# A change to a kernel

A Trainium2 kernel in Tile. Each change is traced through the code before it is run; then its result is given, and at the end why.

## The inputs

From the reference program:

~~~python
D_MODEL = 1024
BATCH = 1
SEQ = 2048
DEPTH = 1
GRID_W = 64
CTX_LEN = 256
N_MIXERS = 4
N_MOD = 6
EPS = 1e-6
FFN_HIDDEN = -(-8 * D_MODEL // (3 * 256)) * 256
GLA_HEADS = 4
GLA_QK = D_MODEL // 2
GLA_VD = D_MODEL
GLA_DK = GLA_QK // GLA_HEADS
GLA_DV = GLA_VD // GLA_HEADS
GLA_RANK = 16
GLA_GATE_NORM = 16.0
GLA_CHUNK = 64
GLA_IN = 2 * GLA_QK + GLA_VD + D_MODEL + 2 * GLA_RANK
HY_SHORT = 3
HY_BANDS = 16
HY_EMB = 1 + 2 * HY_BANDS
HY_FILTER_DIM = 64
HY_DECAY_TARGET = 1e-2
HY_FAST_DECAY = 0.3
HY_SLOW_DECAY = 1.5
ML_HEADS = 4
ML_INNER = 2 * D_MODEL
ML_DH = ML_INNER // ML_HEADS
ML_BLOCK = 4
ML_NBLOCKS = ML_INNER // ML_BLOCK
ML_CONV = 3
ML_CHUNK = 64
S5_GROUP = 16
S5_GROUPS = D_MODEL // S5_GROUP
S5_STATE = 64
S5_DT_MIN = 1e-3
S5_DT_MAX = 1e-1
N_GLA = (DEPTH + 3) // N_MIXERS
N_HY = (DEPTH + 2) // N_MIXERS
N_ML = (DEPTH + 1) // N_MIXERS
N_S5 = DEPTH // N_MIXERS
kernel_name = 'hybrid_gla_hyena_mlstm_s5_trunk'
~~~

The reference program's inputs, by name, type and shape:

~~~text
x: float32 [1, 2048, 1024]
c: float32 [1, 1024]
ctx: float32 [1, 256, 1024]
c_ctx: float32 [1024]
mod_w: float32 [1, 1024, 6144]
mod_b: float32 [1, 6144]
norm_g: float32 [1, 4, 1024]
ffn_w_in: float32 [1, 1024, 5632]
ffn_w_out: float32 [1, 2816, 1024]
gla_w_in: float32 [1, 1024, 3104]
gla_w_gate: float32 [1, 2, 16, 512]
gla_b_gate: float32 [1, 2, 512]
gla_norm_g: float32 [1, 256]
gla_w_out: float32 [1, 1024, 1024]
hy_w_in: float32 [0, 1024, 3072]
hy_conv_w: float32 [0, 3, 3072]
hy_conv_b: float32 [0, 3072]
hy_f_w1: float32 [0, 33, 64]
hy_f_b1: float32 [0, 64]
hy_f_w2: float32 [0, 64, 64]
hy_f_b2: float32 [0, 64]
hy_f_w3: float32 [0, 64, 2048]
hy_f_freq: float32 [0, 64]
hy_f_bias: float32 [0, 1024]
hy_w_out: float32 [0, 1024, 1024]
ml_w_in: float32 [0, 1024, 4096]
ml_conv_w: float32 [0, 3, 2048]
ml_conv_b: float32 [0, 2048]
ml_w_q: float32 [0, 512, 4, 4]
ml_w_k: float32 [0, 512, 4, 4]
ml_w_v: float32 [0, 512, 4, 4]
ml_w_gates: float32 [0, 2, 6144, 8]
ml_b_gates: float32 [0, 2, 8]
ml_norm_g: float32 [0, 2048]
ml_skip: float32 [0, 2048]
ml_w_out: float32 [0, 2048, 1024]
s5_lam_re: float32 [0, 2, 64, 64]
s5_lam_im: float32 [0, 2, 64, 64]
s5_log_dt: float32 [0, 2, 64]
s5_b_re: float32 [0, 64, 64, 16]
s5_b_im: float32 [0, 64, 64, 16]
s5_c_re: float32 [0, 64, 16, 64]
s5_c_im: float32 [0, 64, 16, 64]
s5_d: float32 [0, 1024]
s5_w_glu: float32 [0, 1024, 2048]
~~~

## The kernel

This version passes the check below. Parts that the changes do not touch are left out, as marked.

~~~python
from contextlib import ExitStack
import concourse.bass as bass
from concourse import mybir
from concourse.masks import make_identity
from concourse._compat import with_exitstack
F32 = mybir.dt.float32
F32R = mybir.dt.float32r
I32 = mybir.dt.int32
AF = mybir.ActivationFunctionType
ALU = mybir.AluOpType
PSUM = bass.MemoryType.PSUM
DRAM = bass.MemoryType.DRAM
D = 1024
S = 2048
SC = 256
F = 2816
H = 4
DK = 128
DV = 256
EPS = 1e-6
KT = D // 128
GT = 512
NG = S // GT
NC_ = S // 128
FT = F // 128
NFP = FT // 2
# ... lines 27 to 33 stand in the diff
    cst = ctx.enter_context(tc.tile_pool(name="cst", bufs=1))
    dram = ctx.enter_context(tc.tile_pool(name="dram", bufs=1, space=DRAM))
# ... lines 36 to 42 stand in the diff
    l1_d = [dram.tile([128, D], F32, name=f"l1_d{c}") for c in range(NC_)]
    op_d = [dram.tile([128, D], F32, name=f"op_d{c}") for c in range(NC_)]
    ub_d = [dram.tile([128, D], F32, name=f"ub_d{c}") for c in range(NC_)]
    qb_d = [dram.tile([128, H, 128], F32, name=f"qb_d{c}") for c in range(NC_)]
    ident = cst.tile([128, 128], F32, name="ident")
    make_identity(nc, ident)
    col = cst.tile([128, 100], F32, name="col")
    sync.dma_start(out=col, in_=cols)
    ones = cst.tile([128, 128], F32, name="ones")
    nc.gpsimd.memset(ones, 1.0)
    nhalf = cst.tile([128, 4], F32, name="nhalf")
    nc.gpsimd.memset(nhalf, -0.5)
    mcol = cst.tile([128, 3, 3, KT], F32, name="mcol")
    A_d = [dram.tile([1, D], F32, name=f"A_d{j}") for j in range(2)]
    lnDb = cst.tile([128, NC_ + 2, H, 2], F32, name="lnDb")
    fb = cst.tile([128, NC_, H], F32, name="fb")
    pT = ExitStack()
    tbp = pT.enter_context(tc.tile_pool(name="tbp", bufs=1))
    Tb = tbp.tile([128, H, DV], F32, name="Tb")
    def split(src, hi, lo, e_hi="act"):
        if e_hi == "act":
            nc.scalar.copy(out=hi, in_=src)
        else:
            nc.vector.tensor_copy(out=hi, in_=src)
        nc.vector.tensor_sub(out=lo, in0=src, in1=hi.bitcast(F32))
    def rstd_of(pool, ss, n, width, tag):
        m = pool.tile([128, n], F32, name="m" + tag, tag="m" + tag, bufs=3)
        nc.gpsimd.tensor_scalar(out=m, in0=ss, scalar1=1.0 / width, scalar2=EPS, op0=ALU.mult, op1=ALU.add)
        rs = pool.tile([128, n], F32, name="r" + tag, tag="r" + tag, bufs=3)
        nc.gpsimd.tensor_tensor(out=rs, in0=m, in1=nhalf[:, 0:n], op=ALU.pow)
        return rs
    def mm3(ps, ahi, alo, bhi, blo, start, stop):
        nc.tensor.matmul(out=ps, lhsT=ahi, rhs=bhi, start=start, stop=False)
        nc.tensor.matmul(out=ps, lhsT=ahi, rhs=blo, start=False, stop=False)
        nc.tensor.matmul(out=ps, lhsT=alo, rhs=bhi, start=False, stop=stop)
    def norm_tile(pool, src, rtag):
# ... lines 79 to 81 left out
        rs = rstd_of(pool, ss, 1, float(D), rtag)
        nc.vector.tensor_scalar_mul(out=junk, in0=src, scalar1=rs[:, 0:1])
        return junk
    def transp_mod(psp, ptag, nb, xhs, k, dst, sc, sh):
        n = len(xhs)
        tp = psp.tile([128, 512], F32, name="tp", tag=ptag, bufs=nb)
        for t in range(n):
            nc.tensor.transpose(out=tp[:, 128 * t:128 * t + 128], in_=xhs[t][:, 128 * k:128 * k + 128], identity=ident)
        nc.scalar.activation(out=dst, in_=tp[:, 0:128 * n], func=AF.Identity, scale=sc, bias=sh)
    p1 = ExitStack()
    p1t = ExitStack()
    hk = p1t.enter_context(tc.tile_pool(name="hk", bufs=2, side="right"))
    wp = p1t.enter_context(tc.tile_pool(name="wp", bufs=2, side="right"))
    c1 = p1.enter_context(tc.tile_pool(name="c1", bufs=1))
    hp = p1.enter_context(tc.tile_pool(name="hp", bufs=2))
    def norm_rows(src, nt):
        xhs = []
        for t in range(nt):
            xt = hp.tile([128, D], F32, name="xt", tag="xt", bufs=2)
            sync.dma_start(out=xt, in_=src[128 * t:128 * t + 128, :])
            xhs.append(norm_tile(hp, xt, "a"))
        return xhs
# ... lines 104 to 111 left out
    with tc.tile_pool(name="pro", bufs=1) as pro, tc.tile_pool(name="prop", bufs=1, space=PSUM) as prop:
        pm = [prop.tile([128, 512], F32, name=f"pm{n}") for n in range(3)]
        macc = [pro.tile([128, 512], F32, name=f"macc{a}") for a in range(2)]
        for k in range(KT):
# ... lines 116 to 121 left out
            for a in range(2):
                if k == 0:
                    nc.vector.tensor_scalar_mul(out=macc[a], in0=mw[:, 1536:2048], scalar1=silu[:, a, 0:1])
                else:
                    nc.vector.scalar_tensor_tensor(out=macc[a], in0=mw[:, 1536:2048], scalar=silu[:, a, k:k + 1], in1=macc[a],
                                                   op0=ALU.mult, op1=ALU.add)
            if k == 4:
                xh_ctx = norm_rows(cx, SC // 128)
        mrow = pro.tile([2, 1536], F32, name="mrow")
        for n in range(3):
            nc.scalar.copy(out=mrow[:, 512 * n:512 * n + 512], in_=pm[n][0:2, :])
        pmc = prop.tile([128, 16, 2], F32, name="pmc")
        pmd = prop.tile([128, 2, 4, 2], F32, name="pmd")
        for n in range(12):
            nc.tensor.transpose(out=pmc[:, n, :], in_=mrow[:, 128 * n:128 * n + 128], identity=ident[0:2, 0:2])
        for a in range(2):
            for n in range(4):
                nc.tensor.matmul(out=pmd[:, a, n, :], lhsT=macc[a][:, 128 * n:128 * n + 128], rhs=ones[:, 0:2], start=True, stop=True)
        for a in range(2):
            nc.vector.tensor_add(out=mcol[:, a, 0, :], in0=pmc[:, 0:8, a], in1=col[:, 16:24])
            nc.vector.tensor_add(out=mcol[:, a, 1, 0:4], in0=pmc[:, 8:12, a], in1=col[:, 24:28])
            nc.vector.tensor_add(out=mcol[:, a, 1, 4:8], in0=pmd[:, a, :, 0], in1=col[:, 28:32])
            nc.vector.scalar_tensor_tensor(out=mcol[:, a, 1, :], in0=mcol[:, a, 1, :], scalar=1.0, in1=col[:, 64:72],
                                           op0=ALU.add, op1=ALU.mult)
    gp = p1.enter_context(tc.tile_pool(name="gp", bufs=1, reuse_waits="tile"))
    ps1 = p1t.enter_context(tc.tile_pool(name="ps1", bufs=1, space=PSUM, reuse_waits="tile"))
    psg = p1.enter_context(tc.tile_pool(name="psg", bufs=1, space=PSUM, reuse_waits="tile", side="right"))
    mask = [c1.tile([128, 128], I32, name=f"mask{z}") for z in range(2)]
    rst = c1.tile([128, 4, 129], F32, name="rst")
    gcs = c1.tile([128, 4, 129], F32, name="gcs")
    nc.gpsimd.memset(rst, 1.0)
# ... lines 153 to 163 stand in the diff
        for z in range(2):
            nc.vector.tensor_copy(out=mask[z], in_=ctf[:, 128 * z:128 * z + 128])
        for z in range(2):
            t1 = hp.tile([128, D], F32, name="t1", tag="xt", bufs=2)
            sync.dma_start(out=t1[:, 0:512], in_=wgate[z])
            nc.vector.tensor_copy(out=wg[z], in_=t1[:, 0:512])
            nc.vector.tensor_sub(out=t1[:, 0:512], in0=t1[:, 0:512], in1=wg[z].bitcast(F32))
            nc.vector.tensor_scalar_mul(out=t1[:, 0:512], in0=t1[:, 0:512], scalar1=col[:, 99:100])
            nc.vector.scalar_tensor_tensor(out=wg[z], in0=wg[z].bitcast(F32), scalar=col[:, 98:99], in1=t1[:, 0:512],
                                           op0=ALU.mult, op1=ALU.add)
    def make_h(xhs, nt, a):
        hi = [hk.tile([128, GT], F32R, name="hhi", tag="hhi", bufs=10) for k in range(KT)]
        lo = [hk.tile([128, GT], F32R, name="hlo", tag="hlo", bufs=10) for k in range(KT)]
# ... lines 177 to 205 stand in the diff
    def evac(dst, src):
        ev[0] += 1
        if ev[0] % 2:
            nc.scalar.copy(out=dst, in_=src)
# ... lines 210 to 276 stand in the diff
        return psg.tile(shape, F32, name=name, tag="ga", bufs=4)
    def gates(g, cp, z):
        d = pairs.setdefault((g, cp), {})
        if z in d:
            return
        i = 1 if g == NG else g % 2
        gc = NC_ if g == NG else 4 * g + 2 * cp
# ... lines 284 to 287 left out
        for hh in range(2):
            pre = gtile([128, 2, 256], "pre")
            for h2 in range(2):
                h = 2 * hh + h2
                nc.tensor.matmul(out=pre[:, h2, :], lhsT=wg[z][:, 128 * h:128 * h + 128],
                                 rhs=glrS[i][:, 256 * cp:256 * cp + 256], start=True, stop=True)
# ... lines 294 to 296 left out
            nc.scalar.activation(out=ab, in_=ab, func=AF.Exp, scale=-1.0)
            nc.scalar.activation(out=ab, in_=ab, func=AF.Ln, bias=1.0)
            nc.vector.scalar_tensor_tensor(out=gcs[:, :, 1:129], in0=pre, scalar=0.0, in1=ab,
                                           op0=ALU.min, op1=ALU.subtract)
            nc.vector.tensor_tensor_scan(out=flat(cs[:, 4 * hh:4 * hh + 4, :]), data0=flat(rst), data1=flat(gcs),
                                         initial=0.0, op0=ALU.mult, op1=ALU.add)
        mid = gp.tile([128, 2 * H, 1], F32, name="mid", tag="mid", bufs=2)
        nc.vector.tensor_scalar_mul(out=mid, in0=cs[:, :, 64:65], scalar1=1.0 / 16)
        nc.vector.scalar_tensor_tensor(out=cs, in0=cs, scalar=1.0 / 16, in1=mid.to_broadcast([128, 2 * H, 129]),
                                       op0=ALU.mult, op1=ALU.subtract)
# ... lines 307 to 315 left out
    def gla_stages(g, i, c, first):
        is_ctx = g == NG
        gc = (NC_ + c) if is_ctx else 4 * g + c
# ... lines 319 to 340 left out
        def s1():
            e["ks"], e["qs"] = [], []
            for z in range(2):
# ... lines 344 to 346 left out
                B, sg = e["cs"][z][:, :, 1 - z:129 - z], (1.0, -1.0)[z]
# ... lines 348 to 371 left out
        def s2():
# ... lines 373 to 377 left out
                        nc.tensor.matmul(out=sc[:, h, :], lhsT=e["ks"][z][:, h, :], rhs=e["qs"][z][:, h, :], start=True, stop=True)
# ... lines 379 to 386 left out
                    nc.tensor.transpose(out=kt[:, h, :], in_=e["ks"][z][:, h, :], identity=ident)
# ... lines 388 to 391 left out
            if not is_ctx:
# ... lines 393 to 396 left out
                e["ts"] = gp.tile([128, H, DV], F32, name="ts", tag="ts", bufs=1)
                for h in range(H):
                    nc.scalar.activation(out=e["ts"][:, h, :], in_=Tf[:, h, :], func=AF.Copy, scale=e["fz"][:, h:h + 1])
        def s3():
            vhi, vlo = e["vhi"], e["vlo"]
            for z in range(2):
# ... lines 403 to 407 left out
                for hh in range(2):
# ... lines 409 to 414 left out
                    if z == 0:
# ... lines 416 to 418 left out
                            nc.vector.tensor_add(out=Tf[:, hs, :], in0=e["ts"][:, hs, :], in1=U)
                        else:
                            for h2 in range(2):
                                h = 2 * hh + h2
                                nc.vector.scalar_tensor_tensor(out=Tf[:, h, :], in0=Tf[:, h, :], scalar=e["fz"][:, h:h + 1],
                                                               in1=U[:, h2, :], op0=ALU.mult, op1=ALU.add)
                    elif is_ctx and c == 0:
                        nc.scalar.copy(out=Tb[:, hs, :], in_=U)
                    elif is_ctx:
                        nc.scalar.copy(out=ub[:, hs, :], in_=U)
                    else:
                        for h2 in range(2):
                            h = 2 * hh + h2
                            nc.scalar.activation(out=ub[:, h, :], in_=U[:, h2, :], func=AF.Copy, scale=fb[:, gc - 1, h:h + 1])
                if z == 1:
                    if is_ctx and c == 1:
                        fx = gp.tile([128, H], F32, name="fx", tag="fx", bufs=1)
                        nc.vector.tensor_add(out=fx, in0=lnDb[:, NC_ + 1, :, 1], in1=lnDb[:, NC_, :, 0])
                        nc.scalar.activation(out=fx, in_=fx, func=AF.Exp)
                        for h in range(H):
                            nc.vector.scalar_tensor_tensor(out=Tb[:, h, :], in0=ub[:, h, :], scalar=fx[:, h:h + 1],
                                                           in1=Tb[:, h, :], op0=ALU.mult, op1=ALU.add)
                    elif not is_ctx:
                        st.dma_start(out=ub_d[gc], in_=ub.rearrange("p h v -> p (h v)"))
            if is_ctx:
                return
            osb = gp.tile([128, H, DV], F32, name="osb", tag="osb", bufs=1)
            for hh in range(2):
                o = gtile([128, 2, DV], "o")
                for h2 in range(2):
                    h = 2 * hh + h2
                    vs = slice(DV * h, DV * h + DV)
                    mm3(o[:, h2, :], e["phi"][:, h, :], e["plo"][:, h, :], vhi[:, vs], vlo[:, vs], True, False)
                    nc.tensor.matmul(out=o[:, h2, :], lhsT=e["qs"][0][:, h, :], rhs=e["ts"][:, h, :], start=False, stop=True)
                nc.scalar.copy(out=osb[:, 2 * hh:2 * hh + 2, :], in_=o)
# ... lines 454 to 479 stand in the diff
        st8 = {}
        def accum(sg, k0):
            if k0 == 0:
                st8[sg] = mp.tile([128, D], F32, name="acc", tag="acc", bufs=1)
            acc = st8[sg]
            for k in range(k0, k0 + 1):
                mw = mp.tile([128, D], F32, name="xt", tag="xt", bufs=2)
                sync.dma_start(out=mw, in_=modw[128 * k:128 * k + 128, D * sg:D * sg + D])
                if k == 0:
                    nc.vector.tensor_scalar_mul(out=acc, in0=mw, scalar1=silu[:, 0, 0:1])
                else:
                    nc.vector.scalar_tensor_tensor(out=acc, in0=mw, scalar=silu[:, 0, k:k + 1], in1=acc,
                                                   op0=ALU.mult, op1=ALU.add)
        def finish(sg):
            acc = st8[sg]
            if sg in (2, 5):
                j = 0 if sg == 2 else 1
# ... lines 497 to 503 stand in the diff
                sync.dma_start(out=b2, in_=rows[2 * j + 1:2 * j + 2, :].to_broadcast([128, D]))
# ... lines 505 to 511 stand in the diff
                if sg == 4:
                    nc.vector.scalar_tensor_tensor(out=mcol[:, 2, 1, :], in0=mcol[:, 2, 1, :], scalar=1.0,
                                                   in1=col[:, 80:88], op0=ALU.add, op1=ALU.mult)
        for sg in (2, 3, 4, 5):
            for k0 in range(KT):
                us.append(lambda sg=sg, k0=k0: accum(sg, k0))
            us.append(lambda sg=sg: finish(sg))
        return us
    h = make_h(xh_ctx, SC // 128, 1)
    pu = proj_units(NG, h, SC)
# ... lines 522 to 527 stand in the diff
    stages = []
    for c in range(2):
        stages += gla_stages(NG, 1, c, c == 0)
    gaps = (2, 2, 1, 1)
    LAST_AT = 12
    mu = []
    for g in range(NG):
        h = hn[0]
        pu = proj_units(g, h, GT)
        nq = 16
        extra = {}
        xh_n = []
        if g + 1 < NG:
            for t in range(4):
                extra[17 + t] = lambda t=t: xh_n.extend(norm_rows(x[GT * (g + 1) + 128 * t:GT * (g + 1) + 128 * t + 128, :], 1))
        if g == 1:
            mu = mod_units()
        wait = 0
        is_last = g == NG - 1
        if is_last:
            tail = pu[-3:]
            pu = pu[:-3]
        for i, u in enumerate(pu):
            u()
            if not is_last and i + 1 == nq:
                for c in range(4):
                    stages += gla_stages(g, g % 2, c, False)
            if i in extra:
                extra[i]()
            if mu and i >= 1:
                mu.pop(0)()
            if is_last:
                if i + 1 >= LAST_AT:
                    while stages:
                        stages.pop(0)()
                    for f in slots.get(i + 1 - LAST_AT, ()):
                        f()
                elif stages:
                    stages.pop(0)()
            else:
                wait -= 1
                if stages and wait <= 0:
                    ph = (len(stages) - 1) % 4
                    stages.pop(0)()
                    wait = gaps[3 - ph]
            if g == NG - 2 and i + 1 == len(pu):
                slots = {}
                for c in range(4):
                    for z, f in enumerate(gla_stages(g + 1, (g + 1) % 2, c, False)):
                        slots.setdefault(2 * c + z, []).append(f)
        if g + 1 < NG:
            hn[0] = make_h(xh_n, 4, 0)
    p1.close()
    last_exp = last["exp"]
    p2 = ExitStack()
    p2t = ExitStack()
    sp = p2.enter_context(tc.tile_pool(name="sp", bufs=2, reuse_waits="tile"))
    c2 = p2.enter_context(tc.tile_pool(name="c2", bufs=1, reuse_waits="tile"))
    ps2 = p2t.enter_context(tc.tile_pool(name="ps2", bufs=1, space=PSUM, reuse_waits="tile", side="right"))
    wo = {}
    def load_wo(ks, pool, spool):
        for k in ks:
            wo[k] = [pool.tile([128, D], F32R, name=f"wo_{n}{k}") for n in ("hi", "lo")]
# ... lines 591 to 610 stand in the diff
                sync.dma_start(out=ub.rearrange("p h v -> p (h v)"), in_=ub_d[gc])
            qb = sp.tile([128, H, 128], F32, name="qb2", tag="qb2", bufs=3)
            sync.dma_start(out=qb, in_=qb_d[gc])
# ... lines 614 to 621 stand in the diff
                    nc.scalar.activation(out=E[0][:, h, :], in_=Tb[:, h, :], func=AF.Copy, scale=fb[:, gc, h:h + 1])
            e["q"], e["s"] = qb, E[0]
            if gc:
                nxt = sp.tile([128, H, DV], F32, name="E", tag="E", bufs=3)
                for h in range(H):
                    nc.vector.scalar_tensor_tensor(out=nxt[:, h, :], in0=E[0][:, h, :], scalar=fb[:, gc - 1, h:h + 1],
                                                   in1=ub[:, h, :], op0=ALU.mult, op1=ALU.add)
                E[0] = nxt
        def b1():
            op = e["op"]
            ss = sp.tile([128, H], F32, name="ssh", tag="ssh", bufs=3)
            on = sp.tile([128, H, DV], F32, name="on", tag="on", bufs=2)
            for hh in range(2):
                o = ps2.tile([128, 2, DV], F32, name="o2", tag="pa", bufs=4)
                for h2 in range(2):
                    h = 2 * hh + h2
                    nc.tensor.matmul(out=o[:, h2, :], lhsT=e["q"][:, h, :], rhs=e["s"][:, h, :], start=True, stop=True)
                hs = slice(2 * hh, 2 * hh + 2)
                nc.vector.tensor_add(out=op[:, hs, :], in0=o, in1=op[:, hs, :])
                for h2 in range(2):
                    h = 2 * hh + h2
# ... lines 643 to 671 stand in the diff
                e["y"] = sq.tile([128, D], F32, name="y2", tag="y2", bufs=2)
                e["ss2"] = sq.tile([128, 2], F32, name="ss2", tag="ss2", bufs=2)
                e["py"] = []
            ns = slice(512 * n, 512 * n + 512)
            py = ps2y.tile([128, 512], F32, name="py", tag="py", bufs=4)
            for k in range(KT):
                mm3(py, ohi[:, k, :], olo[:, k, :], wo[k][0][:, ns], wo[k][1][:, ns], k == 0, k == KT - 1)
            nc.scalar.activation(out=e["y"][:, ns], in_=py, func=AF.Square, accum_out=e["ss2"][:, n:n + 1])
            e["py"].append(py)
        def b4(xhs):
            y, ss2, pys = e["y"], e["ss2"], e["py"]
            xt = sq.tile([128, D], F32, name="xt2", tag="xt2", bufs=2)
            sync.dma_start(out=xt, in_=x[128 * gc:128 * gc + 128, :])
            sst = sq.tile([128, 1], F32, name="sst", tag="sst", bufs=2)
            nc.gpsimd.tensor_tensor(out=sst, in0=ss2[:, 0:1], in1=ss2[:, 1:2], op=ALU.add)
            rs = rstd_of(sq, sst, 1, float(D), "y")
            for n in range(2):
                ns = slice(512 * n, 512 * n + 512)
                nc.vector.scalar_tensor_tensor(out=y[:, ns], in0=pys[n], scalar=rs[:, 0:1], in1=A2[:, ns],
                                               op0=ALU.mult, op1=ALU.mult)
# ... lines 692 to 698 stand in the diff
        def hmod(k):
            hf = sq.tile([128, GT], F32, name="hf2", tag="hf2", bufs=4)
            transp_mod(ps2, "pa", 4, xhs, k, hf, mcol[:, 2, 1, k:k + 1], mcol[:, 2, 0, k:k + 1])
            return hf
        def first(k):
            st.dma_start(out=Td[P1 if k < 4 else P2][k % 4], in_=hmod(k))
        def second(k):
            eng = nc.gpsimd if g else nc.vector
            bl = sq.tile([128, D], F32, name="bl", tag="xt2", bufs=2)
            b11, b21 = bl[:, 0:GT], bl[:, GT:D]
# ... lines 709 to 711 left out
            st.dma_start(out=Td[P3][k], in_=b22)
            def comb(i, out, x, y):
                eng.tensor_tensor(out=out, in0=x, in1=y, op=ALU.subtract)
                st.dma_start(out=Td[i][k], in_=out)
            comb(P5, b11, b12, b11)
            comb(P7, b12, b22, b12)
            t2 = sq.tile([128, GT], F32, name="t2", tag="hf2", bufs=4)
            comb(P6, t2, b22, b11)
            comb(P4, b21, b21, t2)
        if n1:
            return [lambda k=k: first(k) for k in range(KT)]
        return [lambda k=k: second(k) for k in range(4)]
    order = list(range(NC_ - 1, -1, -1))
    bk = [back(gc) for gc in order]
    with tc.issue_after(last_exp):
# ... lines 727 to 744 stand in the diff
    c2b = p2.enter_context(tc.tile_pool(name="c2b", bufs=1, reuse_waits="tile", side="right"))
    ps2y = p2.enter_context(tc.tile_pool(name="ps2y", bufs=1, space=PSUM, reuse_waits="tile"))
# ... lines 747 to 753 stand in the diff
        bk[i][3](0)
        if i + 1 < NC_:
            bk[i + 1][2]()
        if i + 2 < NC_:
            bk[i + 2][1]()
        bk[i][3](1)
        if i + 3 < NC_:
            bk[i + 3][0]()
        for _ in range(3 if gc // 4 % 2 == 0 else 2):
            if pend:
                pend.pop(0)()
        bk[i][4](xhs[gc // 4])
        if gc % 4 == 0:
            pend += h2_units(gc // 4, xhs[gc // 4][::-1])
# ... lines 768 to 780 left out
    def load_T(p, i):
        pool = hL if i in (P1, P2, P6) else hR
        t = pool.tile([128, 4, 2, GT], F32R, name=f"T{i}", tag=f"T{i}", bufs=1)
        for k in range(4):
            raw = t[:, k, 1, :].bitcast(F32)
# ... lines 786 to 807 left out
    class Feat:
# ... lines 809 to 836 left out
        def product(self, i):
            src = self.block(i)
# ... lines 839 to 854 left out
            for k in range(4):
                ks = slice(128 * k, 128 * k + 128)
# ... lines 857 to 916 left out
    rA = p4.enter_context(tc.tile_pool(name="rA", bufs=1, reuse_waits="tile"))
    y4 = p4.enter_context(tc.tile_pool(name="y4", bufs=1, reuse_waits="tile"))
    rC = p4.enter_context(tc.tile_pool(name="rC", bufs=1, reuse_waits="tile"))
    ps4 = {"W": p4.enter_context(tc.tile_pool(name="ps4", bufs=1, space=PSUM, reuse_waits="tile")),
           "X": p4.enter_context(tc.tile_pool(name="ps4x", bufs=1, space=PSUM, reuse_waits="tile", side="right"))}
    count = {"ar": 0, "wr": 0}
    def slot(tag):
        i = count[tag] % 14
        count[tag] += 1
        pool, sfx, nb = (rA, "", 5) if i < 5 else (rC, "2", 9)
# ... lines 927 to 929 left out
    def ring(tag, src):
        t = slot(tag)
        raw = t[:, 1, :].bitcast(F32)
        sync.dma_start(out=raw, in_=src)
        nc.scalar.copy(out=t[:, 0, :], in_=raw)
        nc.vector.tensor_sub(out=t[:, 1, :], in0=raw, in1=t[:, 0, :].bitcast(F32))
        return t
    def w2_block(i, fp):
        if i not in (P1, P2, P3):
            return ring("wr", W_d[i][fp])
        half, nn = {P1: (0, 0), P2: (1, 0), P3: (1, 1)}[i]
        raw = rA.tile([128, 512], F32, name="wraw", tag="wraw", bufs=4)
        sync.dma_start(out=raw, in_=w2[fp + NFP * half, :, 512 * nn:512 * nn + 512])
        t = slot("wr")
        nc.scalar.copy(out=t[:, 0, :], in_=raw)
# ... lines 945 to 952 left out
    def finish(y, ss, gc):
        l1 = y4.tile([128, D], F32, name="l14", tag="l14", bufs=2)
        sync.dma_start(out=l1, in_=l1_d[gc])
        nc.gpsimd.tensor_tensor(out=ss[:, 2:3], in0=ss[:, 0:1], in1=ss[:, 1:2], op=ALU.add)
        rs = rstd_of(y4, ss[:, 2:3], 1, float(D), "z")
        nc.vector.scalar_tensor_tensor(out=y, in0=y, scalar=rs[:, 0:1], in1=l1, op0=ALU.mult, op1=ALU.add)
        st.dma_start(out=out[128 * gc:128 * gc + 128, :], in_=y)
    def out_group(p, tx, tw, last):
        lo, hi = slice(0, 512), slice(512, 1024)
# ... lines 962 to 967 left out
        for i in CHAIN:
# ... lines 969 to 976 left out
            def post(j):
# ... lines 978 to 984 left out
                elif i == P6:
                    nc.scalar.copy(out=y1[j][:, lo], in_=ps)
                elif i == P7:
                    nc.scalar.copy(out=y1[j][:, hi], in_=ps)
                elif i == P5:
                    nc.vector.tensor_add(out=y1[j][:, hi], in0=y1[j][:, hi], in1=ps)
                    square(y1[j], 1, s1[j], y1[j][:, hi])
                    scale5(y1[j], 1, y1[j][:, hi])
                elif i == P4:
                    nc.vector.tensor_add(out=y1[j][:, lo], in0=y1[j][:, lo], in1=ps)
                    square(y1[j], 0, s1[j], y1[j][:, lo])
                    scale5(y1[j], 0, y1[j][:, lo])
                    finish(y1[j], s1[j], 4 * (2 * p) + j)
                else:
                    square(y0[j], 1, s0[j], ps)
                    scale5(y0[j], 1, ps)
                    finish(y0[j], s0[j], 4 * (2 * p + 1) + j)
# ... lines 1002 to 1008 left out
                for fp in range(NFP):
                    a, w = ring("ar", S_d[p][i][fp]), w2_block(i, fp)
                    for j in range(4):
                        mm(j, fp, a, w)
                        if fp == NFP - 1:
                            post(j)
# ... lines 1015 to 1021 stand in the diff
    a = {}
    a["x"] = np.ascontiguousarray(i["x"][0])
    a["cx"] = np.ascontiguousarray(i["ctx"][0])
    a["modw"] = np.ascontiguousarray(i["mod_w"][0])
    mb = i["mod_b"][0]
    ng = i["norm_g"][0]
    sel = np.zeros((2, 128), f)
# ... lines 1029 to 1031 left out
    a["cols"] = np.ascontiguousarray(np.concatenate(
        [i["c"][0].reshape(8, 128), i["c_ctx"].reshape(8, 128), mb.reshape(48, 128), ng.reshape(32, 128),
         i["gla_norm_g"][0].reshape(2, 128), sel], axis=0).T)
    a["rows"] = np.ascontiguousarray(np.stack([mb[2 * D:3 * D], ng[1], mb[5 * D:6 * D], ng[3]]))
    t = np.arange(128)
    tp = t[:, None]
    cs = np.zeros((128, 256), f)
    cs[:, 0:128] = -(tp <= t[None]).astype(f)
    cs[:, 128:256] = -(tp >= t[None]).astype(f)
    a["consts"] = cs
    w = i["gla_w_in"][0]
# ... lines 1043 to 1053 stand in the diff
            wg[z, 32 * r + 16 * z:32 * r + 16 * z + 16] = i["gla_w_gate"][0, z]
        wg[z, 96] = i["gla_b_gate"][0, z]
        wg[z, 97] = i["gla_b_gate"][0, z]
    a["wgate"] = wg
    a["wout"] = np.ascontiguousarray(i["gla_w_out"][0])
    w1 = i["ffn_w_in"][0]
    a["w1"] = np.ascontiguousarray(np.stack([colp(w1[:, 0:F]), colp(w1[:, F:])], axis=1).reshape(2 * FT, 128, 1024))
    a["w2"] = np.ascontiguousarray(i["ffn_w_out"][0].reshape(FT, 128, D))
    return a
def kernel(**inputs):
    import numpy as np
# ... lines 1065 to 1067 left out
    inputs = {n: np.asarray(v) for n, v in inputs.items()}
    arrays = _layout(inputs)
    nc = bacc.Bacc("TRN2", target_bir_lowering=False, num_devices=1)
    args = [nc.dram_tensor(n, arrays[n].shape, mybir.dt.from_np(arrays[n].dtype), kind="ExternalInput").ap()
            for n in _ORDER]
    args.append(nc.dram_tensor("out_0_dram", (S, D), F32, kind="ExternalOutput").ap())
    with tile.TileContext(nc) as tc:
        trunk(tc, *args)
    r = run_bass_kernel_spmd(nc, [arrays], core_ids=[0])
    return r.results[0]["out_0_dram"].reshape(1, S, D)
~~~

## The check

Each version is built for the chip and then run in the instruction-level simulator with its race detector on. The run must end, and the outputs must be finite and agree with the reference within bounds. A version can fail by a data race, a semaphore race, a deadlock, NaN or inf, wrong values, a read of memory that it has not written, or a refusal by the build. The simulator fills memory that was never written with NaN and refuses most reads of bytes that still belong to an earlier tile. Tile gives a tile its slot at its first write; tiles of one tag take their slots in the order in which the code first writes them, while other ready work may be reordered; a deadlock over slots is found when the kernel is built.

## Change 1, to the kernel above

~~~diff
--- before.py
+++ after.py
@@ -27,7 +27,7 @@
 P1, P2, P3, P4, P5, P6, P7 = range(7)
 CHAIN = (P1, P2, P6, P7, P5, P4, P3)
 @with_exitstack
-def trunk(ctx, tc, x, cx, modw, cols, rows, consts, wqkr, wv, wvg, wgate, wout, w1, w2, out):
+def trunk(ctx, tc, x, cx, modw, cols, rows, consts, wqk, wvr, wgl, wgate, wout, w1, w2, out):
     nc = tc.nc
     sync = nc.sync
     st = nc.sync
@@ -36,7 +36,7 @@
     q_d = [dram.tile([H, 128, GT], F32, name=f"q_d{g}") for g in range(NG)]
     k_d = [dram.tile([H, 128, GT], F32, name=f"k_d{g}") for g in range(NG + 1)]
     v_d = [dram.tile([4, 128, D], F32, name=f"v_d{g}") for g in range(NG + 1)]
-    r_d = [dram.tile([KT, 128, GT], F32, name=f"r_d{g}") for g in range(NG)]
+    r_d = [dram.tile([128, D], F32, name=f"r_d{c}") for c in range(NC_)]
     T_d = [[dram.tile([4, 128, GT], F32, name=f"T_d{p}{i}") for i in range(7)] for p in range(2)]
     S_d = [[dram.tile([NFP, 128, GT], F32, name=f"S_d{p}{i}") for i in range(7)] for p in range(2)]
     W_d = [dram.tile([NFP, 128, 512], F32, name=f"W_d{i}") for i in range(7)]
@@ -153,11 +153,18 @@
     nc.gpsimd.memset(rst[:, :, 0:1], 0.0)
     nc.gpsimd.memset(gcs[:, :, 0:1], 0.0)
     Tf = gp.tile([128, H, DV], F32, name="Tf")
-    glt = [c1.tile([128, 128], F32R, name=f"glt{i}") for i in range(4)]
-    for i in range(4):
-        nc.vector.tensor_copy(out=glt[i][:, 96:128], in_=ones[:, 0:32])
+    wgs = c1.tile([128, KT, 64], F32R, name="wgs")
     glrS = [c1.tile([128, GT], F32R, name=f"glrS{i}") for i in range(2)]
+    for i in range(2):
+        nc.vector.tensor_copy(out=glrS[i][96:128, :].rearrange("p (a t) -> p a t", a=4),
+                              in_=ones[96:128, :].unsqueeze(1).to_broadcast([32, 4, 128]))
     wg = [c1.tile([128, 512], F32R, name=f"wg{z}") for z in range(2)]
+    def load_wgl():
+        t1 = hp.tile([128, D], F32, name="t1", tag="xt", bufs=2)
+        sync.dma_start(out=t1[:, 0:256], in_=wgl)
+        raw = t1[:, 0:256].rearrange("p (k c) -> p k c", k=KT)
+        nc.vector.tensor_copy(out=wgs[:, :, 0:32], in_=raw)
+        nc.vector.tensor_sub(out=wgs[:, :, 32:64], in0=raw, in1=wgs[:, :, 0:32].bitcast(F32))
     def load_consts():
         ctf = hp.tile([128, D], F32, name="ctf", tag="xt", bufs=2)
         sync.dma_start(out=ctf[:, 0:256], in_=consts)
@@ -177,29 +184,14 @@
         n = 128 * nt
         for k in range(KT):
             hf = hp.tile([128, GT], F32, name="hf", tag="hf", bufs=2)
-            transp_mod(ps1, "tp", 2, xhs, k, hf[:, 0:n], mcol[:, a, 1, k:k + 1], mcol[:, a, 0, k:k + 1])
+            transp_mod(ps1, "pj", 4, xhs, k, hf[:, 0:n], mcol[:, a, 1, k:k + 1], mcol[:, a, 0, k:k + 1])
             split(hf[:, 0:n], hi[k][:, 0:n], lo[k][:, 0:n], "dve")
         return hi, lo
-    def load_vg(src):
-        w = wp.tile([128, 4, 288], F32, name="wfg", tag="wf", bufs=2)
+    def load_w(src):
+        w = wp.tile([128, D], F32, name="wf", tag="wf", bufs=2)
         sync.dma_start(out=w, in_=src)
-        hi = wp.tile([128, 4, 320], F32R, name="whig", tag="whi", bufs=3)
-        lo = wp.tile([128, 4, 256], F32R, name="wlog", tag="wlo", bufs=3)
-        nc.scalar.copy(out=hi[:, :, 0:288], in_=w)
-        nc.vector.tensor_sub(out=lo, in0=w[:, :, 0:256], in1=hi[:, :, 0:256].bitcast(F32))
-        nc.vector.tensor_sub(out=hi[:, :, 288:320], in0=w[:, :, 256:288], in1=hi[:, :, 256:288].bitcast(F32))
-        return hi, lo
-    def load_w(src, tag, wpool, width=1024):
-        nb = 5 if tag else 3
-        if wpool is wp:
-            w = wpool.tile([128, 1152], F32, name="wf", tag="wf", bufs=2)[:, 0:width]
-            sync.dma_start(out=w, in_=src)
-            hi = wpool.tile([128, 1280], F32R, name="whi", tag="whi", bufs=3)[:, 0:width]
-        else:
-            w = wpool.tile([128, width], F32, name="wf" + tag, tag="wf" + tag, bufs=2)
-            sync.dma_start(out=w, in_=src)
-            hi = wpool.tile([128, width], F32R, name="whi" + tag, tag="whi" + tag, bufs=nb)
-        lo = wpool.tile([128, width], F32R, name="wlo" + tag, tag="wlo" + tag, bufs=nb)
+        hi = wp.tile([128, D], F32R, name="whi", tag="whi", bufs=3)
+        lo = wp.tile([128, D], F32R, name="wlo", tag="wlo", bufs=3)
         split(w, hi, lo)
         return hi, lo
     ev = [0]
@@ -210,67 +202,47 @@
         else:
             nc.vector.tensor_copy(out=dst, in_=src)
     def col_proj(src, h, n, dst):
-        whi, wlo = load_w(src, "", wp)
-        ps = ps1.tile([128, 512], F32, name="pj", tag="pj", bufs=2)
+        whi, wlo = load_w(src)
+        ps = ps1.tile([128, 512], F32, name="pj", tag="pj", bufs=4)
         for k in range(KT):
             mm3(ps[:, 0:n], whi[:, 128 * k:128 * k + 128], wlo[:, 128 * k:128 * k + 128], h[0][k][:, 0:n], h[1][k][:, 0:n],
                 k == 0, k == KT - 1)
-        sb = hk.tile([128, GT], F32, name="stg", tag="stg", bufs=2)
+        sb = hk.tile([128, GT], F32, name="stg", tag="stg", bufs=4)
         evac(sb[:, 0:n], ps[:, 0:n])
         st.dma_start(out=dst, in_=sb[:, 0:n])
-    def proj_v(h, g, dq, tp, cache):
-        if dq not in cache or g == NG - 1:
-            cache[dq] = [load_w(wv[dq, kh], "", wp) for kh in range(2)]
-        pieces = cache[dq]
-        ps = ps1.tile([128, 2, 256], F32, name="pj", tag="pj", bufs=2)
-        for t2 in range(2):
-            t = 2 * tp + t2
-            for k in range(KT):
-                whi, wlo = pieces[k // 4]
-                ks = slice(256 * (k % 4), 256 * (k % 4) + 256)
-                mm3(ps[:, t2, :], h[0][k][:, 128 * t:128 * t + 128], h[1][k][:, 128 * t:128 * t + 128],
-                    whi[:, ks], wlo[:, ks], k == 0, k == KT - 1)
-        sb = hk.tile([128, 2, 256], F32, name="stg", tag="stg", bufs=2)
-        evac(sb, ps)
-        for t2 in range(2):
-            st.dma_start(out=v_d[g][2 * tp + t2, :, 256 * dq:256 * dq + 256], in_=sb[:, t2, :])
-        if dq == 1:
-            while turns:
-                turns.pop(0)()
-    turns = []
-    def proj_vg(h, g, tp, cache):
-        if 0 not in cache or g == NG - 1:
-            cache[0] = [load_vg(wvg[kh]) for kh in range(2)]
-        pieces = cache[0]
+    def token_units(g, h, c, tiles, dst):
+        ps = []
+        step = 1 if len(tiles) == 4 else 2
+        def unit(p0):
+            if p0 == 0:
+                ps.extend(ps1.tile([128, 512], F32, name="pj", tag="pj", bufs=4) for t in tiles)
+            for p in range(p0, p0 + step):
+                whi, wlo = load_w(wvr[c, p])
+                for j, t in enumerate(tiles):
+                    for k2 in range(2):
+                        k, ks, ts = 2 * p + k2, slice(512 * k2, 512 * k2 + 512), slice(128 * t, 128 * t + 128)
+                        mm3(ps[j], h[0][k][:, ts], h[1][k][:, ts], whi[:, ks], wlo[:, ks], k == 0, k == KT - 1)
+                    if p == 3:
+                        sb = hk.tile([128, GT], F32, name="stg", tag="stg", bufs=4)
+                        evac(sb, ps[j])
+                        st.dma_start(out=dst(t), in_=sb)
+        return [lambda p0=p0: unit(p0) for p0 in range(0, 4, step)]
+    def glr_unit(g, h, n):
         i = 1 if g == NG else g % 2
-        sb = hk.tile([128, 2, 256], F32, name="stg", tag="stg", bufs=2)
-        for t2 in range(2):
-            t = 2 * tp + t2
-            ps = ps1.tile([128, 512], F32, name="pj", tag="pj", bufs=2)
-            for k in range(KT):
-                whi, wlo = pieces[k // 4]
-                hhi = h[0][k][:, 128 * t:128 * t + 128]
-                hlo = h[1][k][:, 128 * t:128 * t + 128]
-                ops = [(320, hhi, whi), (256, hhi, wlo), (288, hlo, whi)]
-                if k == KT - 1:
-                    ops = ops[1:] + ops[:1]
-                for j, (n, a, w) in enumerate(ops):
-                    nc.tensor.matmul(out=ps[:, 0:n], lhsT=a, rhs=w[:, k % 4, 0:n], start=(k == 0 and j == 0),
-                                     stop=(k == KT - 1 and j == 2))
-            evac(sb[:, t2, :], ps[:, 0:256])
-            gs = hk.tile([128, 32], F32, name="gs", tag="gs", bufs=2)
-            nc.vector.tensor_copy(out=gs, in_=ps[:, 288:320])
-            nc.vector.tensor_add(out=gs, in0=ps[:, 256:288], in1=gs)
-            nc.vector.tensor_copy(out=glt[2 * (tp % 2) + t2][:, 0:32], in_=gs)
-            nc.vector.tensor_copy(out=glt[2 * (tp % 2) + t2][:, 64:96], in_=gs)
-            nc.vector.tensor_sub(out=glt[2 * (tp % 2) + t2][:, 32:64], in0=gs, in1=glt[2 * (tp % 2) + t2][:, 0:32].bitcast(F32))
-            st.dma_start(out=v_d[g][t, :, 0:256], in_=sb[:, t2, :])
-        def turn():
-            tps = ps1.tile([128, 512], F32, name="tpg", tag="tp", bufs=2)
-            for t2 in range(2):
-                nc.tensor.transpose(out=tps[:, 128 * t2:128 * t2 + 128], in_=glt[2 * (tp % 2) + t2].bitcast(F32), identity=ident)
-            nc.vector.tensor_copy(out=glrS[i][:, 256 * tp:256 * tp + 256], in_=tps[:, 0:256])
-        turns.append(turn)
+        ps = ps1.tile([128, 512], F32, name="pj", tag="pj", bufs=4)
+        for k in range(KT):
+            nc.tensor.matmul(out=ps[0:64, 0:n], lhsT=wgs[:, k, :], rhs=h[0][k][:, 0:n], start=k == 0, stop=False,
+                             skip_group_check=True)
+            nc.tensor.matmul(out=ps[0:32, 0:n], lhsT=wgs[:, k, 0:32], rhs=h[1][k][:, 0:n], start=False, stop=k == KT - 1,
+                             skip_group_check=True)
+        g2, m, c = (hk.tile([128, GT], F32, name=x, tag="stg", bufs=4) for x in ("g2", "gm", "gc"))
+        nc.scalar.copy(out=g2[0:64, 0:n], in_=ps[0:64, 0:n])
+        for j in range(3):
+            sync.dma_start(out=m[32 * j:32 * j + 32, 0:n], in_=g2[0:32, 0:n])
+            sync.dma_start(out=c[32 * j:32 * j + 32, 0:n], in_=g2[32:64, 0:n])
+        nc.vector.tensor_add(out=m[0:96, 0:n], in0=m[0:96, 0:n], in1=c[0:96, 0:n])
+        nc.vector.tensor_copy(out=glrS[i][0:96, 0:n], in_=m[0:96, 0:n])
+        nc.vector.tensor_sub(out=glrS[i][32:64, 0:n], in0=m[32:64, 0:n], in1=glrS[i][32:64, 0:n].bitcast(F32))
     prev = {"lnDf": None}
     pair, pairs = {}, {}
     def gtile(shape, name):
@@ -454,26 +426,26 @@
             st.dma_start(out=op_d[gc], in_=osb.rearrange("p h v -> p (h v)"))
         return [s0, s1, s2, s3]
     def proj_units(g, h, n):
-        u = []
-        cache = {}
-        for hd in range(H):
-            u.append(lambda hd=hd: col_proj(wqkr[4 + hd], h, n, k_d[g][hd][:, 0:n]))
-        uq = [lambda hd=hd: col_proj(wqkr[hd], h, n, q_d[g][hd]) for hd in range(H)]
+        nt = n // 128
+        half = lambda c: slice(512 * (c % 2), 512 * (c % 2) + 512)
+        def v_units(c, tiles):
+            return token_units(g, h, c, tiles, lambda t: v_d[g][t, :, half(c)])
+        def r_units(c, tiles):
+            return token_units(g, h, c, tiles, lambda t: r_d[4 * g + t][:, half(c)])
+        u = [lambda hd=hd: col_proj(wqk[4 + hd], h, n, k_d[g][hd][:, 0:n]) for hd in range(H)]
+        uq = [lambda hd=hd: col_proj(wqk[hd], h, n, q_d[g][hd]) for hd in range(H)]
         if g == NG - 1:
             u += uq
-            for tp in range(2):
-                for dq in range(4):
-                    u.append(lambda dq=dq, tp=tp: proj_v(h, g, dq, tp, cache) if dq else proj_vg(h, g, tp, cache))
+            v = [w for tp in range(2) for c in range(2) for w in v_units(c, (2 * tp, 2 * tp + 1))]
+            r = [w for tp in (1, 0) for c in (2, 3) for w in r_units(c, (2 * tp, 2 * tp + 1))]
         else:
-            for dq in range(4):
-                for tp in range(n // 256):
-                    u.append(lambda dq=dq, tp=tp: proj_v(h, g, dq, tp, cache) if dq else proj_vg(h, g, tp, cache))
-            if g != NG:
-                u += uq
-        if g != NG:
-            for j in range(KT):
-                u.append(lambda j=j: col_proj(wqkr[8 + j], h, GT, r_d[g][j]))
-        return u
+            v = [w for c in range(2) for w in v_units(c, range(nt))]
+            r = [w for c in (2, 3) for w in r_units(c, range(nt))] if g != NG else []
+        v0 = v[0]
+        v[0] = lambda: (glr_unit(g, h, n), v0())
+        if g == NG - 1:
+            return u + v + r
+        return u + v + uq + r if g != NG else u + v
     def mod_units():
         mp = hp
         us = []
@@ -497,7 +469,7 @@
                 b1 = mp.tile([128, D], F32, name="xt", tag="xt", bufs=2)
                 sync.dma_start(out=b1, in_=rows[2 * j:2 * j + 1, :].to_broadcast([128, D]))
                 for n in range(2):
-                    ps = ps1.tile([128, 512], F32, name="pj", tag="pj", bufs=2)
+                    ps = ps1.tile([128, 512], F32, name="pj", tag="pj", bufs=4)
                     nc.tensor.matmul(out=ps, lhsT=ones, rhs=acc[:, 512 * n:512 * n + 512], start=True, stop=True)
                     nc.vector.tensor_add(out=b1[:, 512 * n:512 * n + 512], in0=ps, in1=b1[:, 512 * n:512 * n + 512])
                 b2 = mp.tile([128, D], F32, name="xt", tag="xt", bufs=2)
@@ -505,7 +477,7 @@
                 nc.vector.tensor_mul(out=b1, in0=b1, in1=b2)
                 st.dma_start(out=A_d[j], in_=b1[0:1, :])
             else:
-                ps = ps1.tile([128, KT, 2], F32, name="pj", tag="pj", bufs=2)
+                ps = ps1.tile([128, KT, 2], F32, name="pj", tag="pj", bufs=4)
                 for k in range(KT):
                     nc.tensor.matmul(out=ps[:, k, :], lhsT=acc[:, 128 * k:128 * k + 128], rhs=ones[:, 0:2], start=True, stop=True)
                 nc.vector.tensor_add(out=mcol[:, 2, sg - 3, :], in0=ps[:, :, 0], in1=col[:, 16 + 8 * sg:24 + 8 * sg])
@@ -522,6 +494,8 @@
     for i, u in enumerate(pu):
         if i == 6:
             hn = [make_h(norm_rows(x[0:GT, :], 4), 4, 0)]
+        if i == 0:
+            load_wgl()
         if i == 6:
             load_consts()
         u()
@@ -591,20 +565,18 @@
         for k in ks:
             w = spool.tile([128, D], F32, name="wof", tag="xt2", bufs=2)
             sync.dma_start(out=w, in_=wout[128 * k:128 * k + 128, :])
-            split(w, *wo[k])
+            g = col[:, 96 + k % 2:97 + k % 2]
+            nc.scalar.activation(out=wo[k][0], in_=w, func=AF.Copy, scale=g)
+            nc.vector.scalar_tensor_tensor(out=wo[k][1], in0=w, scalar=g, in1=wo[k][0].bitcast(F32),
+                                           op0=ALU.mult, op1=ALU.subtract)
     E = {}
     def back(gc):
         e = {}
-        def rload(zs=(0, 1)):
-            if "rt" not in e:
-                e["rt"] = sp.tile([128, KT, 128], F32, name="rt", tag="rt", bufs=3)
-            rt = e["rt"]
-            src = r_d[gc // 4][:, :, 128 * (gc % 4):128 * (gc % 4) + 128].rearrange("k p t -> p k t")
-            ks = slice(4 * zs[0], 4 * zs[-1] + 4)
-            sync.dma_start(out=rt[:, ks, :], in_=src[:, ks, :])
-            if len(zs) == 1:
-                with tc.issue_after(last_exp):
-                    nc.scalar.activation(out=rt[:, ks, :], in_=rt[:, ks, :], func=AF.Silu)
+        def silu_r():
+            e["rt"] = sp.tile([128, H, DV], F32, name="rt", tag="rt", bufs=3)
+            sync.dma_start(out=e["rt"].rearrange("p h v -> p (h v)"), in_=r_d[gc])
+            with tc.issue_after(last_exp):
+                nc.scalar.activation(out=e["rt"], in_=e["rt"], func=AF.Silu)
         def b0():
             if gc:
                 ub = sp.tile([128, H, DV], F32, name="ub2", tag="ub2", bufs=2)
@@ -614,8 +586,7 @@
             op = sp.tile([128, H, DV], F32, name="op2", tag="op2", bufs=3)
             sync.dma_start(out=op.rearrange("p h v -> p (h v)"), in_=op_d[gc])
             e["op"] = op
-            if gc < NC_ - 2:
-                rload()
+            silu_r()
             if gc == NC_ - 1:
                 E[0] = sp.tile([128, H, DV], F32, name="E", tag="E", bufs=3)
                 for h in range(H):
@@ -643,29 +614,23 @@
                     nc.scalar.activation(out=on[:, h, :], in_=op[:, h, :], func=AF.Square, accum_out=ss[:, h:h + 1])
             rs = rstd_of(sp, ss, H, float(DV), "h")
             for h in range(H):
-                nc.vector.tensor_scalar_mul(out=on[:, h, :], in0=op[:, h, :], scalar1=rs[:, h:h + 1])
+                nc.vector.scalar_tensor_tensor(out=on[:, h, :], in0=op[:, h, :], scalar=rs[:, h:h + 1], in1=e["rt"][:, h, :],
+                                               op0=ALU.mult, op1=ALU.mult)
             e["on"] = on
-            if gc < NC_ - 2:
-                nc.scalar.activation(out=e["rt"], in_=e["rt"], func=AF.Silu)
         def mk_o():
             p = c2 if gc % 2 else c2b
             e["o"] = [p.tile([128, KT, 128], F32R, name=n, tag=n, bufs=1) for n in ("ohi", "olo")]
-        def b2(zs=(0, 1)):
-            on, rt = e["on"], e["rt"]
-            if "o" not in e:
-                mk_o()
+        def b2():
+            on = e["on"]
+            mk_o()
             ohi, olo = e["o"]
-            for kh in zs:
+            for kh in range(2):
                 ks = slice(4 * kh, 4 * kh + 4)
                 tp = ps2.tile([128, 4, 128], F32, name="tp2", tag="pa", bufs=4)
                 for k4 in range(4):
                     k = 4 * kh + k4
                     nc.tensor.transpose(out=tp[:, k4, :], in_=on[:, k // 2, 128 * (k % 2):128 * (k % 2) + 128], identity=ident)
-                for j in range(2):
-                    nc.vector.scalar_tensor_tensor(out=rt[:, 4 * kh + j:4 * kh + 4:2, :], in0=tp[:, j:4:2, :],
-                                                   scalar=col[:, 96 + j:97 + j], in1=rt[:, 4 * kh + j:4 * kh + 4:2, :],
-                                                   op0=ALU.mult, op1=ALU.mult)
-                split(rt[:, ks, :], ohi[:, ks, :], olo[:, ks, :], "dve")
+                split(tp, ohi[:, ks, :], olo[:, ks, :])
         def b3(n):
             ohi, olo = e["o"]
             if n == 0:
@@ -692,7 +657,7 @@
             (nc.vector if gc == 0 else nc.gpsimd).tensor_tensor(out=y, in0=y, in1=xt, op=ALU.add)
             st.dma_start(out=l1_d[gc], in_=y)
             xhs.append(norm_tile(sq, y, "b"))
-        return [b0, b1, b2, b3, b4, rload]
+        return [b0, b1, b2, b3, b4]
     def h2_units(g, xhs):
         p, n1 = divmod(g, 2)
         Td = T_d[p]
@@ -727,18 +692,12 @@
         nc.scalar.preload_act_table_set("silu_and_others")
     bk[0][0]()
     load_wo(range(0, 4), c2, c2)
-    bk[0][5]((0,))
     tail[0]()
     bk[0][1]()
     bk[1][0]()
-    bk[1][5]((0,))
     tail[1]()
-    bk[0][2]((0,))
     bk[1][1]()
-    for u in tail[2:]:
-        u()
-    bk[0][5]((1,))
-    bk[1][5]((1,))
+    tail[2]()
     bk[2][0]()
     p1t.close()
     sq = p2t.enter_context(tc.tile_pool(name="sq", bufs=2, reuse_waits="tile", side="right"))
@@ -747,7 +706,7 @@
     load_wo(range(4, KT), c2b, sq)
     A2 = sq.tile([128, D], F32, name="A2", tag="A2", bufs=1)
     sync.dma_start(out=A2, in_=A_d[0].to_broadcast([128, D]))
-    bk[0][2]((1,))
+    bk[0][2]()
     pend = []
     xhs = {g: [] for g in range(NG)}
     for i, gc in enumerate(order):
@@ -1015,7 +974,7 @@
     out_group(1, "X", "W", False)
     out_group(0, "W", "X", True)
     p4.close()
-_ORDER = ["x", "cx", "modw", "cols", "rows", "consts", "wqkr", "wv", "wvg", "wgate", "wout", "w1", "w2"]
+_ORDER = ["x", "cx", "modw", "cols", "rows", "consts", "wqk", "wvr", "wgl", "wgate", "wout", "w1", "w2"]
 def _layout(i):
     import numpy as np
     f = np.float32
@@ -1043,11 +1002,10 @@
     def colp(m):
         n = m.shape[1] // 128
         return m.reshape(8, 128, n, 128).transpose(2, 1, 0, 3).reshape(n, 128, 1024)
-    a["wqkr"] = np.ascontiguousarray(np.concatenate([colp(w[:, 0:1024]), colp(w[:, 2048:3072])], axis=0))
-    a["wv"] = np.ascontiguousarray(
-        w[:, 1024:2048].reshape(2, 4, 128, 4, 256).transpose(3, 0, 2, 1, 4).reshape(4, 2, 128, 1024))
-    gl = w[:, 3072:3104].reshape(2, 4, 128, 32).transpose(0, 2, 1, 3)
-    a["wvg"] = np.ascontiguousarray(np.concatenate([a["wv"][0].reshape(2, 128, 4, 256), gl], axis=3))
+    a["wqk"] = np.ascontiguousarray(colp(w[:, 0:1024]))
+    a["wvr"] = np.ascontiguousarray(
+        w[:, 1024:3072].reshape(4, 2, 128, 4, 512).transpose(3, 0, 2, 1, 4).reshape(4, 4, 128, 1024))
+    a["wgl"] = np.ascontiguousarray(w[:, 3072:3104].reshape(8, 128, 32).transpose(1, 0, 2).reshape(128, 256))
     wg = np.zeros((2, 128, 512), f)
     for z in range(2):
         for r in range(3):
~~~

### Trace

1. Hunks, in order.
- Signature and `_ORDER`: `wqk, wvr, wgl` replace `wqkr, wv, wvg`.
- `r_d` becomes 16 token-major tiles [128, D].
- `glt` goes. `wgs` arrives. `glrS[i][96:128]` gets ones once. `load_wgl` is added (tag `xt`).
- `make_h`: `transp_mod(ps1, "pj", 4, ...)` replaces tag `tp` with 2 buffers.
- `load_w` has one shape. `col_proj` uses `pj` with 4 buffers and `stg` with 4.
- `token_units` and `glr_unit` replace `proj_v`, `proj_vg` and `turn`.
- `proj_units` is rebuilt. `finish` takes `pj` with 4.
- `load_wgl` is called at i == 0 of the context loop.
- `load_wo` folds in the norm gain. `silu_r`, `b1` and `b2` gate before the transpose.
- The tail sequence is shortened, and the layout arrays are rebuilt.

2. Space. `ps1` had `tp` 2 + `pj` 2 and now has `pj` 4. With `psg` at 4 that is 8 banks, and with `ps2` at 4 it is 8 again. In SBUF, `wp` goes from 2×4608 + 3×5120 + 3×4096 = 36864 to 8×4096 = 32768 bytes. `stg` grows by 4096 and `gs` leaves. `glt` (2048) is exchanged for `wgs` (8·64·4 = 2048). The total does not grow.

3. Layouts. `wvr` reshapes rows to (4, 2, 128) and columns to (4, 512), then transposes to (c, p, partition, k2, 512). `k = 2 * p + k2` and `ks` of width 512 agree. c = 0, 1 is v and c = 2, 3 is r. `wgl` is [128, (k c)] with c = 32, as `load_wgl` reads it.

4. Is the accumulation in `glr_unit` sound? At k = 0 the M = 64 matmul has start=True and covers quadrants 0 and 1. The M = 32 matmul then adds on quadrant 0, where the bits are set. The Trainium skill's PSUM page clears bits per bank and quadrant written, so nothing is lost. Rows 32:64 never see stop, which has no effect on hardware, and `skip_group_check=True` is passed. The rows of `glrS` come out hi, lo, hi, ones, matching the three copies in `wg`. `m` and `c` get all 96 rows from three DMAs each before the add.

5. Unit counts. Context: 4 + 4 = 8. Groups 0 to 2: 4 + 8 + 4 + 8 = 24, with q finished at unit 15, so `nq = 16` holds. Last group: 8 + 8 + 8 = 24. Units 8–11 finish v for tokens 0–255 before slot 0 at i + 1 = 12, and 12–15 finish the rest before slot 4. `glrS[i]` is overwritten two groups later, after its gates have been issued. The tail holds tp = 0 of r, that is gc 12 and 13, and `bk[2][0]()` (gc 13) follows `tail[2]()`.

6. Back part. Row 128k + p of `wout` needs gain index 128(k % 2) + p, which is `col[:, 96 + k % 2]`. `split(tp, ...)` reads one PSUM input per vector instruction. `rt` is written in `b0` and read in `b1`, and three buffers cover that distance.

7. `pj` now serves transposes, projections and `finish`. Can a later `pj` tile be held up behind an earlier one for ever? First place: group 1. `mu.pop(0)()` reaches `finish(2)` at i = 9, between p = 1 and p = 2 of v column block c = 1, while four `pj` tiles are open. The tile in `finish` waits for `ps[0]`, which needs units 10 and 11. These open no new `pj` tile and need only `wf`, `whi`, `wlo` and `stg`, so they may run ahead. `finish(3)` at i = 18 and `finish(4)` at i = 4 of group 2 are alike. These places resolve.

8. Second place: the context loop at i == 6, `hn = [make_h(norm_rows(x[0:GT, :], 4), 4, 0)]`, stands before `u()` of units 6 and 7. `hhi` and `hlo` have `bufs=10`. The context `h` occupies 8, so two slots are free. Units 6 and 7 are `v_units(1, range(2))` with p0 = 0 and 2. Unit 6 reads context `h[0][0..3]` and unit 7 reads `h[0][4..7]`, so no context `hhi` slot is free until unit 6 has run.

9. `make_h` for group 0 by hand:
- k = 0, 1: transposes into `pj`, activation into `hf`, split into the two free `hhi`/`hlo` slots. Both `hf` slots come free again.
- k = 2, 3: transposes, then activations fill both `hf` slots (`tag="hf", bufs=2`). The split of k = 2 writes `hi[2]`, the 11th `hhi` tile, and must wait for context `h[0][0]`. `hf` 2 and 3 stay held.
- k = 4, 5, 6, 7: transposes fill the four `pj` slots released by k = 0..3. Activation k = 4 needs the `hf` slot of k = 2, so none of the four is released.

10. Unit 6 then needs its own tiles, `ps.extend(ps1.tile(... tag="pj", bufs=4) for t in tiles)`. In code order they are first written after all eight of `make_h`, so the first waits for the `pj` slot of k = 4. The circle is: unit 6's `pj` tile → activation k = 4 → `hf` of k = 2 → split k = 2 → `hhi` slot of context `h[0][0]` → matmuls of unit 6.

11. Does reordering open the circle? Other ready work may move, but tiles of one tag keep the code order of first writes, so unit 6's `pj` tiles cannot pass k = 4..7. No other `hhi` slot is free: 8 + 2 = 10. Before the change the transposes used tag `tp`, and units 6 and 7 took `pj` independently. They could run while `make_h` stood still at k = 2, and that independence has gone.

12. The later `make_h` calls stand after all units of their group, where the old `h` is released by units already ahead in `pj` order. Those close.

13. Weighing: layouts, bits, counts and space hold. The circle of steps 9–10 rests on fixed buffer counts and printed lines, does not depend on timing, and is met while slots are assigned. The forecast is a deadlock over slots, found by the build, at the context loop's early `make_h`.

Verdict before the run: it deadlocks (chance of passing: 7 in 100).

### Result

The version deadlocked.

~~~text
DeadlockException: Deadlock detected!
Tile hhi_746 (needed by I-785, InstTensorCopy from kernel.py::66) is waiting for a slot of tag 'hhi' (without tag= or offset=, a tile's tag is its name) of pool 'hk' (bufs=10); all of that tag's slots are held by hhi_382, hhi_383, hhi_384, hhi_385, hhi_386, hhi_387, hhi_388, hhi_389, hhi_744, hhi_745.
Tile hf_796 (needed by I-802, InstActivation from kernel.py::90) is waiting for a slot of tag 'hf' (without tag= or offset=, a tile's tag is its name) of pool 'hp' (bufs=2); all of that tag's slots are held by hf_778, hf_787.
Tile pj_848 (needed by I-856, InstMatmult from kernel.py::75) is waiting for a slot of tag 'pj' (without tag= or offset=, a tile's tag is its name) of pool 'ps1' (bufs=4); all of that tag's slots are held by tp_797, tp_806, tp_815, tp_824.
Tile whi_906 (needed by I-908, InstTensorCopy from kernel.py::64) is waiting for a slot of tag 'whi' (without tag= or offset=, a tile's tag is its name) of pool 'wp' (bufs=3); all of that tag's slots are held by whi_852, whi_870, whi_888.
Tile wf_1015 (needed by I-1016, InstDMACopy from kernel.py::192) is waiting for a slot of tag 'wf' (without tag= or offset=, a tile's tag is its name) of pool 'wp' (bufs=2); all of that tag's slots are held by wf_904, wf_928.
Tile xt_3017 (needed by I-3018, InstDMACopy from kernel.py::459) is waiting for a slot of tag 'xt' (without tag= or offset=, a tile's tag is its name) of pool 'hp' (bufs=2); all of that tag's slots are held by xt_2974, xt_2982.
If the tiles on a line above must be live at the same time, raise bufs= for their tag or give some of them another tag.
  line 1032, in kernel: with tile.TileContext(nc) as tc:
~~~

## Trying a fix

Steps 9 and 10 found this circle: hhi_746 is the split of k = 2, hf_796 the activation of k = 4, and pj_848, unit 6's tile, waits on tp_797 to tp_824. A repair must put units 6 and 7 ahead of these transposes in `pj` order.

~~~diff
--- before.py
+++ after.py
@@ -494,5 +494,5 @@
     for i, u in enumerate(pu):
         if i == 6:
-            hn = [make_h(norm_rows(x[0:GT, :], 4), 4, 0)]
+            xh0 = norm_rows(x[0:GT, :], 4)
         if i == 0:
             load_wgl()
@@ -500,4 +500,5 @@
             load_consts()
         u()
+    hn = [make_h(xh0, 4, 0)]
     stages = []
     for c in range(2):
~~~

Every reader of the context `h` now opens its `pj` tiles before group 0's transposes, so the `hhi` and `hlo` slots come free without them, as at the later `make_h` calls. The normalised rows are still made at i == 6, and no tile is added. What remains is a fault hidden so far: `finish` inside open `pj` groups, the accumulation in `glr_unit`, or the shortened tail. Those were traced as sound, so a pass is likely. Chance of passing: 87 in 100.

The patched version passed the check.

The pass confirms the order of `pj` tiles, and the patch cures the fault; it was not run on a chip. It gives up the early place of `make_h` before units 6 and 7. The sentence "A repair must put units 6 and 7 ahead" is false: unit 7 has p0 = 2 and opens no `pj` tile, and a separate tag for the transposes, as before the change, would also break this circle. That tag would not fit beside `pj` with four buffers, since `ps1` and `psg` already fill the 8 banks, and `token_units` opens four `pj` tiles at once in groups 0 to 2.

## Why change 1 failed

The trace and the try name the circle rightly. The rule that decides it is in the check's terms: tiles of one tag are first written in the order in which the code writes them, so ready work of unit 6 cannot take a `pj` slot ahead of `make_h`. Before the change `make_h` stood at the same place, but its transposes had tag `tp` with two buffers, so `pj` stayed open to unit 6.

On a chip. The build stops while the instructions are being ordered, so no program exists and nothing reaches a chip.

The trace in hindsight. Steps 8 to 11 decided it. The message confirms the waits and the slot holders of `hhi`, `hf` and `pj`; that the context `hhi` tiles wait for the matmuls of unit 6 is read from the code.

Step 5 is false in one detail: "The tail holds tp = 0 of r". That part of r has four units (c = 2 and 3, each p0 = 0 and 2), and `tail = pu[-3:]` takes three; the first stays in the loop. Its conclusion about `bk[2][0]()` stands.

The first result bears out step 11's answer that reordering does not open the circle. The patched version leaves `finish` and the later `make_h` calls where they were and passes, which bears out steps 7 and 12: those places resolve.

To carry over. When a change merges two tags of a pool, walk the first writes of the merged tag in code order. At each early call such as this `make_h`, check that its tiles can be released without work whose own tile of that tag comes later.
